# A change to a kernel

A Trainium2 kernel in raw Bass. Each change is traced through the code before it is run; then its result is given, and at the end why.

## The inputs

From the reference program:

~~~python
D_MODEL = 1024
BATCH = 1
SEQ = 256
DEPTH = 1
RET_HEADS = 8
RET_HEAD_DIM = 64
RET_WIDTH = RET_HEADS * RET_HEAD_DIM
RET_CHUNK = 128
MLA_HEADS = 8
MLA_NOPE_DIM = 64
MLA_ROPE_DIM = 32
MLA_V_DIM = 64
MLA_Q_RANK = 256
MLA_KV_RANK = 128
MLA_WIDTH = MLA_HEADS * MLA_V_DIM
MIX_WIDTH = RET_WIDTH + MLA_WIDTH
IN_WIDTH = 4 * RET_WIDTH + MLA_Q_RANK + MLA_KV_RANK + MLA_ROPE_DIM
D_FF = 2816
CONV_WIDTH = 3
Q_BLOCK = 128
ROPE_BASE = 10000.0
EPS = 1e-6
ATTN_GROUPS = ((128, 1), (512, 4), (2048, 16))
ATTN_HEADS_PER_GROUP = 8
ATTN_HEAD_DIM = 64
ATTN_BLOCK = 128
N_ATTN_HEADS = len(ATTN_GROUPS) * ATTN_HEADS_PER_GROUP
ATTN_QKV_WIDTH = 3 * N_ATTN_HEADS * ATTN_HEAD_DIM
ATTN_OUT = ATTN_HEADS_PER_GROUP * ATTN_HEAD_DIM
GLA_HEADS = 4
GLA_DK = D_MODEL // 2
GLA_DV = D_MODEL
GLA_HK = GLA_DK // GLA_HEADS
GLA_HV = GLA_DV // GLA_HEADS
GLA_GATE_RANK = 16
GLA_TAU = 16.0
GLA_CHUNK = 64
D_FF_2 = 4 * D_MODEL
N_BRANCHES = 2
D_IN = sum(_IN_SIZES)
def setup_inputs(seed=0):
    out = dict(first_inputs(seed))
    for name, value in second_inputs(seed + 1).items():
        if name != "x":
            out[name + "_2"] = value
    return out
def setup_inputs(seed=0):
    import zlib
    import numpy as np
    out = dict(_drawn_inputs(seed))
    spreads = {}
    factors = {'ret_gn_w': 5.306,
     'mla_q_norm_w': 8.0,
     'mla_kv_norm_w': 8.0,
     'ffn_norm_w': 3.346,
     'conv_b': 6.606,
     'norm1_g_2': 3.893,
     'attn_q_norm_g_2': 8.0,
     'attn_k_norm_g_2': 8.0,
     'gla_gate_bias_2': 4.11,
     'gla_out_norm_g_2': 8.0,
     'branch_gate_bias_2': 4.026,
     'norm2_g_2': 3.252}
    for name, (base, spread) in spreads.items():
        noise = np.random.default_rng([zlib.crc32(name.encode()), seed]).standard_normal(out[name].shape)
        drawn = base * np.exp(spread * noise) if base else spread * noise
        out[name] = __import__('jax').numpy.asarray(drawn.astype(out[name].dtype))
    for name, factor in factors.items():
        out[name] = (out[name] * factor).astype(out[name].dtype)
    return out
~~~

## The kernel

This version passes the check below. Parts that the changes do not touch are left out, as marked.

~~~python
from collections import namedtuple
from contextlib import ExitStack
import numpy as np
import concourse.bass as bass
from concourse import mybir
P = 128
F32 = mybir.dt.float32
F32R = mybir.dt.float32r
I32 = mybir.dt.int32
ALU = mybir.AluOpType
ACT = mybir.ActivationFunctionType
AX = mybir.AxisListType
TOKENS, D = 256, 1024
TT = TOKENS // P
KT = D // P
EPS = 1e-6
RAW, RING = 3, 4
HALF = 1024
RH, RD = 8, 64
RW = RH * RD
MH, NOPE, PE_D, MV = 8, 64, 32, 64
QK = NOPE + PE_D
# ... lines 23 to 25 left out
AH, AG, AD = 8, 3, 64
DIL = (1, 4, 16)
GH, GK, GV = 4, 128, 256
# ... lines 29 to 39 left out
VEC = {}
# ... lines 41 to 57 left out
def constants():
# ... lines 59 to 72 left out
    for a in range(TT):
        keys = (a + 1) * P
        d = a * P + i[:, None] - np.arange(keys)[None, :]
        for g, dil in enumerate(DIL):
            ok = (d >= 0) & (d % dil == 0) & (d <= P * dil)
            at = C_DIL + 3 * P * a + g * keys
            t[:, at:at + keys] = np.where(ok, 0.0, NEG)
# ... lines 80 to 83 left out
    t[:, C_LEVEL + LEVELS * P:C_END] = np.eye(P)
    return t
M_FF1 = 16
M_IN2 = M_FF1 + 3 * CH1
# ... lines 88 to 90 left out
M_BR = M_GATE + 8
M_OUT2 = M_BR + 6
M_FF2 = M_OUT2 + 4
# ... lines 94 to 100 stand in the diff
MAGIC = 1.5 * 2 ** 23
ROOT_GUESS = 0x5F3759DF
def slab_table(w):
# ... lines 104 to 107 left out
    w_in, w_in_2 = w.w_in[0], w.w_in_2[0]
    one = chunk(w_in, 2048, 2464) + chunk(w_in, 0, 512) + chunk(w_in, 512, 1024)
    one += [(rows(w.w_uq[0], 0, 2, 0, 768), 768, 0), (rows(w.w_ukv[0], 0, 1, 0, 1024), 512, 0)]
    one += chunk(w_in, 1024, 1536) + chunk(w_in, 1536, 2048)
    mixer = chunk(w.w_out[0], 0, 512) + chunk(w.w_out[0], 512, 1024)
    one += [mixer[n] for n in (0, 2, 1, 3)]
    assert len(one) == M_FF1
    two = chunk(w_in_2, GQ0, GQ0 + 512) + chunk(w_in_2, GK0, GK0 + 512)
    two += [(rows(w_in_2, 0, KT, GA0, GA0 + 16), 64, 0)]
    two += chunk(w_in_2, GV0, GV0 + 512) + chunk(w_in_2, GV0 + 512, GV0 + 1024)
    for g in range(AG):
        for part in range(3):
            two += chunk(w_in_2, part * AW + g * 512, part * AW + g * 512 + 512)
    for c in (GR0, GR0 + 512):
        two += chunk(w_in_2, c, c + 512)
    for c in range(GG0, GG0 + 2048, 256):
        two += [(rows(w_in_2, 0, KT, c, c + 256), HALF, 256)]
    for c in (0, 512):
        two += [(rows(w.w_attn_branch_2[0], 0, 4, c, c + 512), HALF, 512)]
        two += [(rows(w.w_gla_branch_2[0], 0, KT, q, q + 256), HALF, 256) for q in (c, c + 256)]
# ... lines 128 to 130 left out
    return {**dict(enumerate(one)), **{M_IN2 + n: t for n, t in enumerate(two)}}
def ffn_columns(m):
    if m < M_IN2:
# ... lines 134 to 140 stand in the diff
    "trig_arg trig latent_scaled latents_turned latents_hi latents_lo "
    "mla_q_ready mla_k_ready mla_q_turned mla_k_turned mla_qT mla_kT mla_scores mla_masked mla_max mla_exp "
    "mla_turned mla_pt mla_pv mla_o "
    "ret_roped ret_q_turned ret_k_turned ret_qT ret_kT ret_scores ret_masked ret_o_head ret_copied "
# ... lines 145 to 155 left out
def two_blocks_kernel(nc, w, consts, out):
    with ExitStack() as ctx:
# ... lines 158 to 160 left out
        raw = sb("raw", [P, RAW, 2 * HALF])
        w_hi = sb("w_hi", [P, RING, HALF], F32R)
        w_lo = sb("w_lo", [P, RING, HALF], F32R)
        h_hi = sb("h_hi", [P, KT, TOKENS], F32R)
        h_lo = sb("h_lo", [P, KT, TOKENS], F32R)
# ... lines 166 to 171 left out
        heads_newton = sb("heads_newton", [P, 2, 16])
        st = sb("stats", [P, 96])
        arena = sb("arena", [P, 26016])
# ... lines 175 to 180 stand in the diff
        def area(at, *dims):
            n = 1
            for d in dims:
                n *= d
            v = arena[:, at:at + n]
            if len(dims) == 2:
                return v.rearrange("p (a b) -> p a b", b=dims[1])
            if len(dims) == 3:
                return v.rearrange("p (a b c) -> p a b c", b=dims[1], c=dims[2])
            if len(dims) == 4:
                return v.rearrange("p (a b c d) -> p a b c d", b=dims[1], c=dims[2], d=dims[3])
            return v
        def column(name, k=0):
            r = VEC[name][0] + k
            return vec[:, r:r + 1]
        def flat(v):
            return v.rearrange("p a b -> p (a b)")
        def raw_half(r, half, size, cols):
            if not cols:
                return raw[:, r, half * size:(half + 1) * size]
            c = cols // 2
            return raw[:, r, 0:2 * size].rearrange("p (k c) -> p k c", c=cols)[:, :, half * c:(half + 1) * c]
        def pair(c, width=512):
            return bank[:, 2 * (c % 2):2 * (c % 2) + 2, 0:width]
        xn = area(0, TT, D)
        proj = area(4096, TT, 2464)
        causal = area(9024, 3 * P)
        decay = area(9408, RH, 3 * P)
        q_tok = area(12480, TT, MH, QK)
        k_tok = area(14016, TT, MH, QK)
        kv = area(15552, TT, MH, NOPE + MV)
        mqT = area(17600, MH, TOKENS)
        mkT = area(19648, MH, TOKENS)
        rqT = area(21696, RH // 2, TOKENS)
        rkT = area(22720, RH // 2, TOKENS)
# ... lines 216 to 221 stand in the diff
        pos_i = area(25664, TT)
        pos_f = area(25666, TT)
        invf = area(25668, 48)
# ... lines 225 to 264 left out
        def _(sp):
            def load_slab(slot, m, dst, src):
                if not isinstance(m, int) or m >= RAW:
                    sp.wait_ge(s.lo_done, m * 2 - 2 * RAW + 2)
                sp.dma_start(dst, src).then_inc(raw_in[slot], 16)
            def load(m):
                src = table[m][0]
                _, k, c = src.shape
                load_slab(m % RAW, m, raw[:, m % RAW, 0:k * c].rearrange("p (k c) -> p k c", c=c), src)
            def load_ffn(m0, i, src):
# ... lines 275 to 290 stand in the diff
            load_ffn(M_FF1, None, up[:, :, 0:256])
            load_ffn(M_FF1 + 1, None, up[:, :, FF1:FF1 + 256])
            with sp.Fori(0, CH1 // 2) as i:
                for e in range(2):
                    m = M_FF1 + 2 + 3 * e
# ... lines 296 to 299 left out
            load(M_IN2)
            sp.wait_ge(s.mm_done, 2 * M_FF1)
            sp.dma_start(fw, w.final_norm_w.rearrange("(o d) -> o d", o=1).to_broadcast([P, D])).then_inc(s.fw_in, 16)
            sp.dma_start(gate_up[0:16, :], w.gla_gate_up_2[0]).then_inc(s.gate_up_in, 16)
            sp.dma_start(levels, consts[:, C_LEVEL:C_END].rearrange("p (l c) -> p l c", c=P)).then_inc(s.levels_in, 16)
            for m in range(M_IN2 + 1, M_IN2 + 5):
                load(m)
            sp.wait_ge(s.x_added, 1)
            sp.dma_start(dil, consts[:, C_DIL:C_LEVEL]).then_inc(s.dil_in, 16)
# ... lines 309 to 319 left out
            for a in range(TT):
                sp.wait_ge(s.x_added, 2 + a)
                sp.dma_start(out[0].rearrange("(a p) d -> a p d", p=P)[a], x[:, a, :]).then_inc(s.out_stored, 16)
            sp.wait_ge(s.out_stored, 16 * TT)
        @block.gpsimd
        def _(gp):
            steps = 0
            def link(ins):
                nonlocal steps
                steps += 1
                ins.then_inc(s.pool_chain, 1)
                gp.wait_ge(s.pool_chain, steps)
# ... lines 332 to 343 left out
        def _(pe):
# ... lines 345 to 348 left out
            LAST = "last"
# ... lines 350 to 376 left out
            def chunk_rows(n, c, width, lhs, ready=None, halves=(0, 1, 2, 3), kn=2, free=None):
                if halves == LAST:
                    last_halves(n + 2, width, (4, 6), kn, lhs, [[(pair(c, width)[:, a], 0, width)] for a in range(TT)],
                                ready)
                    return
                for e in halves:
                    if e == 0:
                        pe.wait_ge(acc_free[c % 2], c // 2 if free is None else free)
                    half_rows(n + e, width, kn * e, kn, lhs, [[(pair(c, width)[:, a], 0, width)] for a in range(TT)],
                              e == 0, e == KT // kn - 1, ready)
# ... lines 387 to 398 left out
            def turn_x(src, added, banks=(4, 5, 6, 7)):
                for a in range(TT):
                    added(a)
                    for k in range(KT):
                        ins = turn(bank[:, banks[k // 2], k % 2 * TOKENS + a * P:k % 2 * TOKENS + (a + 1) * P],
                                   src[:, a, k * P:(k + 1) * P])
                        if a == 1 and k % 2 == 1:
                            ins.then_inc(s.x_turned, 1)
# ... lines 407 to 414 left out
                    if k % 2 == 1 or k == count - 1:
                        ins.then_inc(done, 1)
# ... lines 417 to 430 stand in the diff
                half_rows(12 + k, 768, k, 1, al, [[(bank[:, UQ_BANKS[a], :], 0, 512),
                                                   (bank[:, UQ_BANKS[a] + 1, 0:256], 512, 768)] for a in range(TT)],
# ... lines 433 to 436 left out
            chunk_rows(16, 7, 512, h, halves=(0, 1), free=2)
            pe.wait_ge(s.acc_free1, 3)
# ... lines 439 to 446 stand in the diff
            for hd in range(MH):
                for a in range(TT):
                    at = hd % 2 * TOKENS + a * P
                    ins = turn(bank[0:QK, 4 + hd // 2, at:at + P], q_tok[:, a, hd, :])
                if hd % 2:
                    ins.then_inc(s.mla_q_turned, 1)
            chunk_rows(20, 8, 512, h, halves=(0,))
            pe.wait_ge(s.mla_k_ready, 1)
            for hd in range(MH):
                if hd % 2 == 0:
                    pe.wait_ge(s.mla_qT, hd // 2 + 1)
                for a in range(TT):
                    at = hd % 2 * TOKENS + a * P
                    ins = turn(bank[0:QK, 4 + hd // 2, at:at + P], k_tok[:, a, hd, :])
                if hd % 2:
                    ins.then_inc(s.mla_k_turned, 1)
            chunk_rows(20, 8, 512, h, halves=(1,))
# ... lines 464 to 505 left out
            pe.wait_ge(s.ret_masked, RH)
# ... lines 507 to 531 left out
            pe.wait_ge(s.mla_masked, MH)
# ... lines 533 to 535 left out
            for c in range(2):
                chunk_rows(26 + 2 * c, C_OUT + c, 512, al,
                           lambda k: pe.wait_ge(s.mixed_lo, k // 2 + 1) if k % 2 == 0 else None,
                           halves=(2, 3) if c == 0 else LAST)
            turn_x(xn, lambda a: pe.wait_ge(s.x_scaled, a + 1))
# ... lines 541 to 570 left out
            turn_x(x, lambda a: pe.wait_ge(s.x_tiles, 2 + a), IN2_BANKS)
# ... lines 572 to 591 left out
            pe.wait_ge(s.gate_up_in, 16)
# ... lines 593 to 720 left out
            turn_x(x, lambda a: pe.wait_ge(s.x_tiles, 4) if a == 0 else pe.wait_ge(s.acc_free0, 19))
# ... lines 722 to 740 left out
        def _(act):
            chain = [0]
            def link(ins):
                chain[0] += 1
                ins.then_inc(s.act_chain, 1)
# ... lines 746 to 753 stand in the diff
                dst = w_hi[:, n % RING, 0:size]
                if cols:
                    dst = dst.rearrange("p (k c) -> p k c", c=cols // 2)
                nc.scalar.copy(dst, raw_half(m % RAW, half, size, cols)).then_inc(s.hi_done, 1)
            def hi(*ns, i=None):
                for n in ns:
                    _, size, cols = table[n // 2] if n // 2 in table else (None, HALF, ffn_columns(n // 2))
                    split_hi(n, size, cols, i)
            def evacuate(dst, src, c, mm, func=ACT.Copy, rms=None):
                act.wait_ge(s.mm_done, mm)
                if rms is None:
                    ins = nc.scalar.activation(dst, src, func)
                else:
                    for a in range(TT):
                        ins = nc.scalar.activation(dst[:, a], src[:, a], func, scale=st[:, rms + a:rms + a + 1])
                ins.then_inc(acc_free[c % 2], 1)
            def mean_squares():
                for a in range(TT):
                    ins = nc.scalar.activation(xn[:, a, :], x[:, a, :], ACT.Square, scale=D ** -0.5,
                                               accum_out=st[:, a:a + 1])
                ins.then_inc(s.ssq, 1)
            def turned_hi(dst, at, count, turned, before, gain, done, banks=(4, 5, 6, 7)):
                for k in range(count):
                    if k % 2 == 0:
                        act.wait_ge(turned, before + k // 2 + 1)
                    ins = nc.scalar.activation(dst[:, at + k, :], bank[:, banks[k // 2], k % 2 * 256:k % 2 * 256 + 256],
                                               ACT.Copy, scale=gain(k))
# ... lines 781 to 792 stand in the diff
            for a in range(TT):
                nc.scalar.activation(xn[:, a, 0:QR], proj[:, a, 2048:2304], ACT.Square, scale=QR ** -0.5,
                                     accum_out=st[:, 4 + a:5 + a])
            for a in range(TT):
# ... lines 797 to 809 stand in the diff
                evacuate(q_tok[:, a].rearrange("p h c -> p (h c)"),
                         flat(bank[:, UQ_BANKS[a]:UQ_BANKS[a] + 2, :])[:, 0:MH * QK], 3 + a, 14)
            hi(18)
            for a in range(TT):
                evacuate(kv[:, a].rearrange("p h c -> p (h c)"), flat(bank[:, UKV_BANKS[a]:UKV_BANKS[a] + 2, :]), 5 + a, 16)
            hi(19, 20, 21)
            for b in range(2):
                act.wait_ge(s.ret_q_turned, b + 1)
                nc.scalar.copy(flat(rqT[:, 2 * b:2 * b + 2, :]), bank[:, 4 + b, :]).then_inc(s.ret_qT, 1)
            hi(22, 23)
            evacuate(proj[:, :, 1024:1536], pair(7), 7, 20, rms=2)
            for r in range(4):
                act.wait_ge(s.mla_q_turned, r + 1)
                nc.scalar.activation(flat(mqT[0:QK, 2 * r:2 * r + 2, :]), bank[0:QK, 4 + r, :], ACT.Copy,
                                     scale=QK ** -0.5).then_inc(s.mla_qT, 1)
            hi(24, 25, 26, 27)
            evacuate(proj[:, :, 1536:2048], pair(8), 8, 24, ACT.Silu, rms=2)
            nc.scalar.activation(st[:, 95:96], column("ones"), ACT.Exp)
            act.wait_ge(s.ret_o_head, RH)
            nc.scalar.copy(proj[:, :, 0:512], bank[:, 6:8, :]).then_inc(s.ret_copied, 1)
            for hd in range(MH + 1):
                if hd == 2:
                    act.wait_ge(s.ret_centred, 1)
                    nc.scalar.activation(xn[:, :, 0:512], proj[:, :, 0:512], ACT.Square,
                                         scale=RD ** -0.5).then_inc(s.ret_sq, 1)
# ... lines 835 to 844 left out
                if hd >= 1:
# ... lines 846 to 848 left out
                    nc.scalar.copy(pT[:, (hd - 1) % 2, :], bank[:, 6, 0:3 * P]).then_inc(s.mla_pt, 1)
# ... lines 850 to 852 left out
            turned_hi(a_hi, 4, 4, s.mixed_turned, 2, lambda k: column("ones", k), s.mixed_hi)
# ... lines 854 to 856 left out
            for half in range(2):
                for a in range(TT):
                    if half == 1:
                        act.wait_ge((s.x_tiles, s.acc_free0)[a], (1, 6)[a])
                    cols = slice(half * 512, half * 512 + 512)
                    at = a + 10 * half
                    ins = nc.scalar.activation(xn[:, a, cols], x[:, a, cols], ACT.Square, scale=D ** -0.5,
# ... lines 864 to 870 stand in the diff
                    bias, scale = VEC["conv_b"][0] + t, CW2 + t
                    ins = nc.scalar.activation(
# ... lines 873 to 875 left out
                        scale=vec[:, bass.ds(j * 2 + scale, 1)] if not isinstance(j, int) else
                        vec[:, 2 * j + scale:2 * j + scale + 1])
                ins.then_inc(s.taps, 1)
            def ff1_chunk(j, e, mm, split1, split2, split3):
# ... lines 880 to 888 left out
                nc.scalar.copy(flat(a_hi[:, 2 * e:2 * e + 2, :]), act1[:, e, :]).then_inc(s.act_hi_done, 1)
                split3()
            n1 = 2 * M_FF1
# ... lines 892 to 898 left out
            ff1_chunk(CH1 - 2, 1, b + 6, lambda: hi(b + 8, b + 9), lambda: hi(b + 10, b + 11), lambda: hi(b + 12, b + 13))
            ff1_chunk(CH1 - 1, 0, b + 12, lambda: hi(b + 14, b + 15), lambda: hi(b + 16, b + 17),
# ... lines 901 to 907 stand in the diff
            mean_squares()
            hi(n2 + 6, n2 + 7)
            act.wait_ge(s.inverse_rms, 2)
            evacuate(gqk[:, 0], pair(C_GLA), C_GLA, n2 + 4, rms=8)
            hi(n2 + 8, n2 + 9, n2 + 10, n2 + 11)
            evacuate(gqk[:, 1], pair(C_GLA + 1), C_GLA + 1, n2 + 8, rms=8)
            hi(n2 + 12, n2 + 13)
            evacuate(ga, pair(C_GLA + 2, 16), C_GLA + 2, n2 + 10, rms=8)
            hi(n2 + 14, n2 + 15, n2 + 16, n2 + 17)
            evacuate(gv[:, :, 0:512], pair(C_GLA + 3), C_GLA + 3, n2 + 14, rms=8)
            act.wait_ge(s.gla_turned, 2)
            nc.scalar.activation(gqT.rearrange("p (b h) t -> p b (h t)", b=2), bank[:, 4:6, :], ACT.Copy,
                                 scale=GK ** -0.5).then_inc(s.gla_qT, 1)
            hi(n2 + 18, n2 + 19, n2 + 20, n2 + 21)
            evacuate(gv[:, :, 512:1024], pair(C_GLA + 4), C_GLA + 4, n2 + 18, rms=8)
# ... lines 923 to 932 left out
            def level_decay(t):
                act.wait_ge(s.gla_diff, t + 1)
                link(nc.scalar.activation(z, z, ACT.Abs))
                nc.scalar.activation(z, z, ACT.Exp, scale=-1.0 / 16).then_inc(s.gla_e, 1)
            def heads_out(t):
# ... lines 938 to 940 left out
                nc.scalar.activation(dst.rearrange("p (b k) t -> p b (k t)", b=2), bank[:, 6:8, :], ACT.Copy,
                                     scale=column(("attn_q_norm_g_2", "attn_k_norm_g_2")[t % 3])).then_inc(s.att_T, 1)
            for t in range(3 * AG + 2):
# ... lines 944 to 949 left out
                else:
                    dst = av[:, :, g * 512:g * 512 + 512] if part == 2 else a_tok[:, part]
                    evacuate(dst, pair(C_ATT + t), C_ATT + t, n + 4, rms=8)
                    if part < 2:
# ... lines 954 to 958 left out
                        nc.scalar.activation(asq, a_tok[:, part], ACT.Square, scale=AD ** -0.5).then_inc(
# ... lines 960 to 964 left out
            for a in range(TT):
                act.wait_ge(s.gla_o, a + 1)
                nc.scalar.copy(go[:, a, :], flat(bank[:, 4 + 2 * a:6 + 2 * a, :])).then_inc(s.gla_go, 1)
# ... lines 968 to 983 left out
            def weights_back(u, part):
# ... lines 985 to 988 left out
                nc.scalar.copy(ppT[:, u % 2, 3 * P * part:3 * P * (part + 1)], bank[:, 6, 0:3 * P]).then_inc(s.att_pt, 1)
# ... lines 990 to 1001 left out
            turned_hi(a_hi, 4, 4, s.go_turned, 0, lambda k: column("gla_out_norm_g_2", k % 2), s.go_hi)
            turned_hi(a_hi, 0, 4, s.oa_turned, 0, lambda k: 1.0, s.oa_hi, (6, 7))
            turned_hi(a_hi, 8, 4, s.go_turned, 2, lambda k: column("gla_out_norm_g_2", k % 2), s.go_hi)
            n = 2 * M_BR
            def mixed_hi(q):
                act.wait_ge(s.mix_ready, q + 1)
                nc.scalar.copy(flat(h_hi[:, 2 * q:2 * q + 2, :]), mix[:, 0, q % 2, :]).then_inc(s.mix_hi, 1)
# ... lines 1009 to 1014 left out
            hi(n + 10, n + 11, n + 12, n + 13)
            mixed_hi(2)
# ... lines 1017 to 1023 stand in the diff
                nc.scalar.activation(relu2[:, e, :], bank[:, e, :], ACT.Relu).then_inc(s.up_relu, 1)
                split1()
                act.wait_ge(s.up_square, j + 1)
                nc.scalar.copy(flat(a_hi[:, 2 * e:2 * e + 2, :]), square2[:, e, :]).then_inc(s.up_hi, 1)
# ... lines 1028 to 1040 left out
        def _(dve):
            chain = [0]
            def link(ins):
                chain[0] += 1
                ins.then_inc(s.dve_chain, 1)
                dve.wait_ge(s.dve_chain, chain[0])
            def lo(*ns, i=None):
                for n in ns:
                    _, size, cols = table[n // 2] if n // 2 in table else (None, HALF, ffn_columns(n // 2))
                    dve.wait_ge(s.hi_done, n + 1 if i is None else i * 12 + n + 1)
                    dst, h = w_lo[:, n % RING, 0:size], w_hi[:, n % RING, 0:size].bitcast(F32)
                    if cols:
                        dst = dst.rearrange("p (k c) -> p k c", c=cols // 2)
                        h = h.rearrange("p (k c) -> p k c", c=cols // 2)
                    nc.vector.tensor_tensor(dst, raw_half(n // 2 % RAW, n % 2, size, cols), h, ALU.subtract).then_inc(
                        s.lo_done, 1)
# ... lines 1057 to 1060 left out
            def inverse_root(v, src=None, done=None, count=None):
# ... lines 1062 to 1064 left out
                for step in range(3):
                    link(nc.vector.scalar_tensor_tensor(t, y, -0.5, v, ALU.mult, ALU.mult))
                    link(nc.vector.tensor_tensor(t, t, y, ALU.mult))
                    ins = nc.vector.scalar_tensor_tensor(y if step < 2 else v, t, 1.5, y, ALU.add, ALU.mult)
                    if step < 2 or done is None:
                        link(ins)
# ... lines 1071 to 1076 left out
            def turned_lo(dst, dst_hi, at, count, hi_done, before, gain, done, banks=(4, 5, 6, 7)):
                for k in range(count):
                    if k % 2 == 0:
                        dve.wait_ge(hi_done, before + k // 2 + 1)
                    ins = nc.vector.scalar_tensor_tensor(
                        dst[:, at + k, :], bank[:, banks[k // 2], k % 2 * 256:k % 2 * 256 + 256], gain(k),
# ... lines 1083 to 1122 stand in the diff
                for t in range(2):
                    ins = nc.vector.tensor_scalar(angle[:, t, a, :], invf, pos_f[:, a:a + 1], None, ALU.mult)
            link(ins)
            for t, turn_ in enumerate((0.25, 0.0)):
                ins = nc.vector.tensor_scalar(turns[:, t], angle[:, t], 0.15915494309189535, turn_, ALU.mult, ALU.add)
            link(ins)
# ... lines 1129 to 1158 stand in the diff
                ins = nc.vector.tensor_copy(k_tok[:, a, :, 0:NOPE], kv[:, a, :, 0:NOPE])
            ins.then_inc(s.mla_k_ready, 1)
            lo(20, 21)
# ... lines 1162 to 1165 left out
            for r in range(4):
                dve.wait_ge(s.mla_k_turned, r + 1)
                nc.vector.tensor_copy(flat(mkT[0:QK, 2 * r:2 * r + 2, :]), bank[0:QK, 4 + r, :]).then_inc(s.mla_kT, 1)
            lo(24)
            dve.wait_ge(s.consts_in, 32)
            for hd in range(RH):
# ... lines 1172 to 1212 left out
            for hd in range(MH):
# ... lines 1214 to 1216 left out
                else:
                    dve.wait_ge(s.ret_o_head, RH - 1 + hd)
                nc.vector.tensor_tensor(sT[:, hd % 2, :], bank[:, 4 + hd % 2, 0:3 * P], causal, ALU.add).then_inc(
# ... lines 1220 to 1237 left out
            turned_lo(a_lo, a_hi, 4, 4, s.mixed_hi, 2, lambda k: column("ones", k), s.mixed_lo)
            lo(31)
            def add_chunk(c, first, mm):
                dve.wait_ge(s.mm_done, mm)
                xc = x[:, :, 512 * (c - first):512 * (c - first) + 512]
                nc.vector.tensor_tensor(xc, pair(c), xc, ALU.add).then_inc(acc_free[c % 2], 1)
            lo(32, 33)
            add_chunk(C_OUT, C_OUT, 30)
            def add_tile(c, first, a, count, done):
                dve.wait_ge((s.tile_done, s.mm_done)[a], count)
                xc = x[:, a, 512 * (c - first):512 * (c - first) + 512]
                nc.vector.tensor_tensor(xc, pair(c)[:, a], xc, ALU.add).then_inc(done, 1)
            add_tile(C_OUT + 1, C_OUT, 0, 1, s.x_tiles)
            add_tile(C_OUT + 1, C_OUT, 1, 32, s.acc_free0)
            dve.wait_ge(s.ssq, 3)
            link(nc.vector.tensor_tensor(st[:, 2:4], st[:, 0:2], st[:, 10:12], ALU.add))
# ... lines 1254 to 1260 stand in the diff
            def convolve(j, e, v):
                dve.wait_ge(s.taps, j * 2 + v + 1)
                for f in range(2):
                    u, y = bank[:, 2 * e + v, f * 256:f * 256 + 256], conv[:, v, e, f * 256:f * 256 + 256]
                    ins = nc.vector.scalar_tensor_tensor(y[:, 1:256], u[:, 0:255], tap(j, CW1 + 22 * v + f), y[:, 1:256],
                                                         ALU.mult, ALU.add)
                ins.then_inc(s.tap1, 1)
                dve.wait_ge(s.tap1, j * 2 + v + 1)
                for f in range(2):
                    u, y = bank[:, 2 * e + v, f * 256:f * 256 + 256], conv[:, v, e, f * 256:f * 256 + 256]
                    ins = nc.vector.scalar_tensor_tensor(y[:, 2:256], u[:, 0:254], tap(j, CW0 + 22 * v + f), y[:, 2:256],
                                                         ALU.mult, ALU.add)
                ins.then_inc((s.gate_conv, s.val_conv)[v], 1)
            def ff1_chunk(j, e, split1, split2, split3):
# ... lines 1275 to 1282 left out
                nc.vector.tensor_tensor(flat(a_lo[:, 2 * e:2 * e + 2, :]), act1[:, e, :],
                                        flat(a_hi[:, 2 * e:2 * e + 2, :]).bitcast(F32), ALU.subtract).then_inc(
# ... lines 1285 to 1297 left out
            def add_down(nth, mm, done, inverse_ms=None):
                for a in range(TT):
                    dve.wait_ge((s.tile_done, s.mm_done)[a], (nth, mm)[a])
                    y = flat(bank[:, 4 + 2 * a:6 + 2 * a, :])
                    if inverse_ms is None:
                        ins = nc.vector.tensor_tensor(x[:, a, :], y, x[:, a, :], ALU.add)
                    else:
# ... lines 1305 to 1316 stand in the diff
            lo(n2 + 4, n2 + 5)
            dve.wait_ge(s.ssq, 5)
# ... lines 1319 to 1327 left out
            link(nc.vector.memset(resets, 1.0))
            nc.vector.memset(resets.rearrange("p (n t) -> p n t", t=P)[:, :, 0:1], 0.0)
            dve.wait_ge(s.gla_soft, 1)
            link(nc.vector.scalar_tensor_tensor(z, z, 0.0, soft, ALU.min, ALU.subtract))
            link(nc.vector.tensor_tensor_scan(run, resets, z, 0.0, ALU.mult, ALU.add))
            nc.vector.memset(g_in, 0.0)
            nc.vector.tensor_copy(r_row, bank[:, 4, TOKENS:2 * TOKENS])
            def level_distance(t):
# ... lines 1336 to 1343 left out
                nc.vector.tensor_tensor(d, r, r[:, :, b // 2 - 1:b // 2].to_broadcast([P, GH * TOKENS // b, b]),
                                        ALU.subtract).then_inc(s.gla_diff, 1)
# ... lines 1346 to 1352 left out
            dve.wait_ge(s.levels_in, 16)
            for t in range(3 * AG + 2):
# ... lines 1355 to 1367 left out
                heads = t < 3 * AG and t % 3 < 2
                if heads:
# ... lines 1370 to 1374 left out
                    nc.vector.tensor_reduce(v, asq.rearrange("p a (h c) -> p a h c", c=AD), AX.X,
                                            ALU.add).then_inc(s.att_ms, 1)
# ... lines 1377 to 1407 left out
            dve.wait_ge(s.dil_in, 16)
            for u in range(2 * AH):
# ... lines 1410 to 1415 left out
                nc.vector.tensor_tensor(p[:, u % 2, 0:keys], src, dil[:, 3 * P * a:3 * P * a + keys],
                                        ALU.add).then_inc(s.att_masked, 1)
# ... lines 1418 to 1445 left out
            def mixed(q, mm):
# ... lines 1447 to 1453 left out
                nc.vector.tensor_tensor(mix[:, 0, q % 2, :], mix[:, 0, q % 2, :], mix[:, 1, q % 2, :],
                                        ALU.add).then_inc(s.mix_ready, 1)
                dve.wait_ge(s.mix_hi, q + 1)
                nc.vector.tensor_tensor(flat(h_lo[:, 2 * q:2 * q + 2, :]), mix[:, 0, q % 2, :],
                                        flat(h_hi[:, 2 * q:2 * q + 2, :]).bitcast(F32), ALU.subtract).then_inc(s.mix_lo, 1)
# ... lines 1459 to 1467 left out
            lo(*range(n + 16, n + 20))
            add_chunk(C_OUT2, C_OUT2, 2 * M_OUT2 + 4)
# ... lines 1470 to 1476 stand in the diff
            nc.vector.reciprocal(st[:, 2:4], st[:, 2:4])
            def ff2_chunk(j, e, split1, split2):
# ... lines 1479 to 1483 left out
                nc.vector.tensor_tensor(flat(a_lo[:, 2 * e:2 * e + 2, :]), square2[:, e, :],
                                        flat(a_hi[:, 2 * e:2 * e + 2, :]).bitcast(F32), ALU.subtract).then_inc(
# ... lines 1486 to 1498 left out
def kernel(**inputs):
# ... lines 1500 to 1502 left out
    arrays, aps = {}, {}
    vectors = {name: np.asarray(inputs[name]).reshape(-1) for name in VEC if name != "ones"}
# ... lines 1505 to 1511 stand in the diff
        arrays[f"in_{name}"] = a
        aps[name] = nc.dram_tensor(f"in_{name}", a.shape, mybir.dt.from_np(a.dtype), kind="ExternalInput").ap()
# ... lines 1514 to 1519 left out
~~~

## The check

Each version is built for the chip and then run in the instruction-level simulator with its race detector on. The run must end, and the outputs must be finite and agree with the reference within bounds. A version can fail by a data race, a semaphore race, a deadlock, NaN or inf, wrong values, a read of memory that it has not written, or a refusal by the build. The simulator fills memory that was never written with NaN and refuses most reads of bytes that still belong to an earlier tile.

## Change 1, to the kernel above

~~~diff
--- before.py
+++ after.py
@@ -94,7 +94,7 @@
 M_END = M_FF2 + 2 * CH2
 C_OUT, C_GLA, C_ATT, C_R = 9, 11, 16, 25
 C_GATE, C_BR, C_OUT2 = 27, 31, 35
-PARTS = ("x", "positions", "w_in", "w_uq", "w_ukv", "w_out", "w_up", "w_down", "final_norm_w", "w_in_2",
+PARTS = ("x", "x_turned", "positions", "w_in", "w_uq", "w_ukv", "w_out", "w_up", "w_down", "final_norm_w", "w_in_2",
          "gla_gate_up_2", "w_attn_branch_2", "w_gla_branch_2", "w_out_2", "w_ff_up_2", "w_ff_down_2", "vectors")
 Parts = namedtuple("Parts", PARTS)
 TWO_PI = (6.28125, 0.0019350051879882812, 3.0199159819e-07)
@@ -134,7 +134,7 @@
         return 0 if m == M_IN2 - 1 or m >= M_FF1 + 2 and (m - M_FF1 - 2) % 3 == 2 else 256
     return 0 if m == M_END - 1 or (m > M_FF2 and (m - M_FF2) % 2 == 0) else 256
 SEMAPHORES = (
-    "x_in ident_in pos_in consts_in vecs_in fw_in gate_up_in levels_in dil_in out_stored "
+    "x_in first_x0 first_x1 first_x2 first_x3 first_w0 first_w1 first_w2 act_warm ident_in pos_in consts_in vecs_in fw_in gate_up_in levels_in dil_in out_stored "
     "hi_done lo_done mm_done acc_free0 acc_free1 "
     "act_chain dve_chain pool_chain "
     "ssq inverse_rms x_scaled x_turned h_hi_done h_lo_done x_added x_tiles tile_done "
@@ -175,6 +175,8 @@
         s = Semaphores(*[ctx.enter_context(nc.semaphore(n)) for n in SEMAPHORES])
         raw_in = [ctx.enter_context(nc.semaphore(f"raw_in{r}")) for r in range(RAW)]
         acc_free = (s.acc_free0, s.acc_free1)
+        first_x = (s.first_x0, s.first_x1, s.first_x2, s.first_x3)
+        first_w = (s.first_w0, s.first_w1, s.first_w2)
         table = slab_table(w)
         IN2_BANKS = (0, 1, 4, 5)
         UQ_BANKS, UKV_BANKS = (2, 4), (6, 0)
@@ -216,6 +218,8 @@
         sT = area(23744, 2, 3 * P)
         pT = area(24512, 2, 3 * P)
         rope_tmp = area(0, 2, RH * RD // 2)
+        gain0 = area(17600, KT)
+        xT = area(17600 + KT, KT, TOKENS)
         r_row = area(2048, TOKENS)
         angle = area(25280, 2, TT, 48)
         turns = area(25472, 2, TT, 48)
@@ -275,16 +279,24 @@
                 m = m0 if i is None else i * 6 + m0
                 k = src.shape[1]
                 load_slab(m0 % RAW, m, raw[:, m0 % RAW, :].rearrange("p (k c) -> p k c", k=k), src)
+            for q in range(4):
+                at = 0 if q == 0 else KT + 2 * q * TOKENS
+                end = KT + 2 * (q + 1) * TOKENS
+                sp.dma_start(arena[:, 17600 + at:17600 + end], w.x_turned[:, at:end]).then_inc(first_x[q], 16)
+                sp.dma_start(raw[:, q // 2, q % 2 * 832:q % 2 * 832 + 832].rearrange("p (k c) -> p k c", c=416),
+                             table[q // 2][0][:, q % 2 * 2:q % 2 * 2 + 2]).then_inc(raw_in[1] if q == 3 else first_w[q], 16)
+            load(2)
+            sp.dma_start(x[:], w.x[0].rearrange("(a p) d -> p a d", p=P)).then_inc(s.x_in, 16)
+            load(3)
             sp.dma_start(ident[:], consts[:, C_IDENT:C_IDENT + P]).then_inc(s.ident_in, 16)
-            sp.dma_start(x[:], w.x[0].rearrange("(a p) d -> p a d", p=P)).then_inc(s.x_in, 16)
-            load(0)
-            load(1)
             sp.dma_start(pos_i.bitcast(I32), w.positions).then_inc(s.pos_in, 16)
             sp.dma_start(invf, consts[:, C_INVF:C_INVF + 48]).then_inc(s.pos_in, 16)
-            load(2)
+            load(4)
+            load(5)
+            load(6)
             sp.dma_start(causal, consts[:, C_CAUSAL:C_CAUSAL + 3 * P]).then_inc(s.consts_in, 16)
             sp.dma_start(decay, consts[:, C_DECAY:C_DIL].rearrange("p (h c) -> p h c", h=RH)).then_inc(s.consts_in, 16)
-            for m in range(3, M_FF1):
+            for m in range(7, M_FF1):
                 load(m)
             up = w.w_up[0].rearrange("(k p) c -> p k c", p=P)
             down = w.w_down[0].rearrange("(n k p) c -> n p k c", k=2, p=P)
@@ -417,14 +429,14 @@
             h, al = (h_hi, h_lo), (a_hi, a_lo)
             def h_ready(norm):
                 return lambda k: pe.wait_ge(s.h_lo_done, 4 * norm + k // 2 + 1) if k % 2 == 0 else None
-            pe.wait_ge(s.ident_in, 16)
-            turn_x(x, lambda a: pe.wait_ge(s.x_in, 16))
             ready = h_ready(0)
             chunk_rows(0, 0, 416, h, ready)
             chunk_rows(4, 1, 512, h)
+            chunk_rows(8, 2, 512, h, halves=(0, 1))
+            pe.wait_ge(s.ident_in, 16)
             pe.wait_ge(s.latent_scaled, 1)
             turn_tiles(3, lambda a, k: proj[:, a, 2048 + k * P:2176 + k * P], s.latents_turned)
-            chunk_rows(8, 2, 512, h)
+            chunk_rows(8, 2, 512, h, halves=(2, 3))
             pe.wait_ge(s.latents_lo, 2)
             pe.wait_ge(s.acc_free1, 1)
             for k in range(2):
@@ -439,8 +451,10 @@
             pe.wait_ge(s.acc_free0, 3)
             pe.wait_ge(s.ret_roped, 1)
             turn_tiles(4, lambda a, k: proj[:, a, k * P:(k + 1) * P], s.ret_q_turned, (4, 5))
+            chunk_rows(16, 7, 512, h, halves=(2,))
+            pe.wait_ge(s.ret_roped, 2)
             turn_tiles(4, lambda a, k: proj[:, a, 512 + k * P:640 + k * P], s.ret_k_turned, (6, 7))
-            chunk_rows(16, 7, 512, h, halves=(2, 3))
+            chunk_rows(16, 7, 512, h, halves=(3,))
             pe.wait_ge(s.mla_q_ready, 1)
             pe.wait_ge(s.ret_qT, 2)
             pe.wait_ge(s.ret_kT, 2)
@@ -746,8 +760,10 @@
                 act.wait_ge(s.act_chain, chain[0])
             def split_hi(n, size, cols, i=None):
                 m, half = n // 2, n % 2
-                if half == 0:
-                    landed = 16 * (m // RAW + 1)
+                if n < 3:
+                    act.wait_ge(first_w[n], 16)
+                elif half == 0 or n == 3:
+                    landed = 16 * (m // RAW + (m % RAW > 0))
                     act.wait_ge(raw_in[m % RAW], landed if i is None else i * 32 + landed)
                 if i is not None or n >= RING:
                     act.wait_ge(s.mm_done, n - RING + 1 if i is None else i * 12 + n - RING + 1)
@@ -781,12 +797,19 @@
                     if k % 2 == 1 or k == count - 1:
                         ins.then_inc(done, 1)
             nc.scalar.dma_start(vec[:], w.vectors).then_inc(s.vecs_in, 16)
-            hi(0)
-            act.wait_ge(s.vecs_in, 16)
-            turned_hi(h_hi, 0, KT, s.x_turned, 0, lambda k: column("attn_norm_w", k), s.h_hi_done)
-            hi(1, 2, 3)
+            act.wait_ge(s.act_warm, 1)
+            nc.scalar.copy(st[:, 95:96], st[:, 94:95])
+            for q in range(4):
+                if q > 0:
+                    act.wait_ge(first_x[q], 16)
+                    for k in (2 * q, 2 * q + 1):
+                        ins = nc.scalar.activation(h_hi[:, k, :], xT[:, k, :], ACT.Copy, scale=gain0[:, k:k + 1])
+                    ins.then_inc(s.h_hi_done, 1)
+                hi(q)
+            hi(4, 5)
+            act.wait_ge(s.x_in, 16)
             mean_squares()
-            hi(4, 5, 6, 7)
+            hi(6, 7)
             act.wait_ge(s.inverse_rms, 1)
             evacuate(proj[:, :, 2048:2464], pair(0, 416), 0, 4, rms=2)
             act.wait_ge(s.acc_free0, 1)
@@ -797,13 +820,15 @@
                 ins = nc.scalar.activation(xn[:, a, QR:QR + KVR], proj[:, a, 2304:2432], ACT.Square,
                                            scale=KVR ** -0.5, accum_out=st[:, 6 + a:7 + a])
             ins.then_inc(s.ssq, 1)
-            hi(8, 9, 10, 11)
+            hi(8, 9, 10)
+            evacuate(proj[:, :, 0:512], pair(1), 1, 8, rms=2)
+            hi(11)
             turned_hi(a_hi, 0, 3, s.latents_turned, 0,
                       lambda k: column("mla_q_norm_w", k) if k < 2 else column("mla_kv_norm_w"), s.latents_hi)
-            evacuate(proj[:, :, 0:512], pair(1), 1, 8, rms=2)
+            hi(12)
             act.wait_ge(s.trig_arg, 1)
             nc.scalar.activation(angle, angle, ACT.Sin).then_inc(s.trig, 1)
-            hi(12, 13, 14, 15)
+            hi(13, 14, 15)
             evacuate(proj[:, :, 512:1024], pair(2), 2, 12, rms=2)
             hi(16, 17)
             for a in range(TT):
@@ -864,7 +889,7 @@
                                                accum_out=st[:, at:at + 1])
             ins.then_inc(s.ssq, 1)
             hi(34, 35)
-            turned_hi(h_hi, 0, KT, s.x_turned, 4, lambda k: column("ffn_norm_w", k), s.h_hi_done)
+            turned_hi(h_hi, 0, KT, s.x_turned, 0, lambda k: column("ffn_norm_w", k), s.h_hi_done)
             def taps(j, e, v):
                 for f in range(2):
                     t = 22 * v + f
@@ -901,7 +926,7 @@
                       lambda: hi(b + 18, b + 19))
             n2 = 2 * M_IN2
             hi(n2 + 2, n2 + 3)
-            turned_hi(h_hi, 0, KT, s.x_turned, 8, lambda k: column("norm1_g_2", k), s.h_hi_done, IN2_BANKS)
+            turned_hi(h_hi, 0, KT, s.x_turned, 4, lambda k: column("norm1_g_2", k), s.h_hi_done, IN2_BANKS)
             mean_squares()
             hi(n2 + 4, n2 + 5)
             act.wait_ge(s.x_added, 1)
@@ -1017,7 +1042,7 @@
             hi(n + 14, n + 15)
             mixed_hi(3)
             hi(*range(n + 16, n + 24))
-            turned_hi(h_hi, 0, KT, s.x_turned, 12, lambda k: column("norm2_g_2", k), s.h_hi_done)
+            turned_hi(h_hi, 0, KT, s.x_turned, 8, lambda k: column("norm2_g_2", k), s.h_hi_done)
             mean_squares()
             def ff2_chunk(j, e, mm, split1, split2):
                 act.wait_ge(s.mm_done, mm)
@@ -1083,40 +1108,49 @@
                         dst_hi[:, at + k, :].bitcast(F32), ALU.mult, ALU.subtract)
                     if k % 2 == 1 or k == count - 1:
                         ins.then_inc(done, 1)
-            def rotate(t, heads, width, lane):
+            def rotate(t, heads, width, lane, a):
                 half = width // 2
-                for a in range(TT):
-                    x1, x2 = t[:, a, :, 0:half], t[:, a, :, half:width]
-                    cos, sin = [angle[:, f, a, lane:lane + half].rearrange("p (o f) -> p o f", o=1).to_broadcast(
-                        [P, heads, half]) for f in range(2)]
-                    t1, t2 = [rope_tmp[:, f, 0:heads * half].rearrange("p (h f) -> p h f", f=half) for f in range(2)]
-                    nc.vector.tensor_tensor(t1, x1, sin, ALU.mult)
-                    nc.vector.tensor_tensor(t2, x2, sin, ALU.mult)
-                    nc.vector.tensor_tensor(x1, x1, cos, ALU.mult)
-                    link(nc.vector.tensor_tensor(x2, x2, cos, ALU.mult))
-                    nc.vector.tensor_tensor(x1, x1, t2, ALU.subtract)
-                    ins = nc.vector.tensor_tensor(x2, x2, t1, ALU.add)
-                    if a == 0:
-                        link(ins)
-                return ins
-            lo(0)
+                x1, x2 = t[:, a, :, 0:half], t[:, a, :, half:width]
+                cos, sin = [angle[:, f, a, lane:lane + half].rearrange("p (o f) -> p o f", o=1).to_broadcast(
+                    [P, heads, half]) for f in range(2)]
+                t1, t2 = [rope_tmp[:, f, 0:heads * half].rearrange("p (h f) -> p h f", f=half) for f in range(2)]
+                nc.vector.tensor_tensor(t1, x1, sin, ALU.mult)
+                nc.vector.tensor_tensor(t2, x2, sin, ALU.mult)
+                nc.vector.tensor_tensor(x1, x1, cos, ALU.mult)
+                link(nc.vector.tensor_tensor(x2, x2, cos, ALU.mult))
+                nc.vector.tensor_tensor(x1, x1, t2, ALU.subtract)
+                return nc.vector.tensor_tensor(x2, x2, t1, ALU.add)
+            nc.vector.memset(st[:, 94:95], 0.0).then_inc(s.act_warm, 1)
+            for q in range(4):
+                if q == 0:
+                    dve.wait_ge(s.first_x0, 16)
+                    for k in range(2):
+                        ins = nc.vector.tensor_scalar(h_hi[:, k, :], xT[:, k, :], gain0[:, k:k + 1], None, ALU.mult)
+                    link(ins)
+                else:
+                    dve.wait_ge(s.h_hi_done, q)
+                for k in (2 * q, 2 * q + 1):
+                    ins = nc.vector.scalar_tensor_tensor(h_lo[:, k, :], xT[:, k, :], gain0[:, k:k + 1],
+                                                         h_hi[:, k, :].bitcast(F32), ALU.mult, ALU.subtract)
+                ins.then_inc(s.h_lo_done, 1)
+                lo(q)
             dve.wait_ge(s.vecs_in, 16)
             fn, n1g = VEC["final_norm_w"][0], VEC["norm1_g_2"][0]
             nc.vector.tensor_tensor(vec[:, n1g:n1g + KT], vec[:, n1g:n1g + KT], vec[:, fn:fn + KT], ALU.mult)
             nc.vector.tensor_scalar(column("attn_q_norm_g_2"), column("attn_q_norm_g_2"), AD ** -0.5, None, ALU.mult)
-            turned_lo(h_lo, h_hi, 0, KT, s.h_hi_done, 0, lambda k: column("attn_norm_w", k), s.h_lo_done)
-            lo(1, 2, 3)
+            lo(4, 5)
             dve.wait_ge(s.ssq, 1)
             inverse_root(st[:, 2:4], st[:, 0:2], s.inverse_rms, 1)
-            lo(4, 5, 6, 7)
+            lo(6, 7)
             dve.wait_ge(s.ssq, 2)
             inverse_root(st[:, 4:8])
+            lo(8)
             for a in range(TT):
                 nc.vector.tensor_scalar(proj[:, a, 2048:2304], proj[:, a, 2048:2304], st[:, 4 + a:5 + a], None, ALU.mult)
                 ins = nc.vector.tensor_scalar(proj[:, a, 2304:2432], proj[:, a, 2304:2432], st[:, 6 + a:7 + a], None,
                                               ALU.mult)
             ins.then_inc(s.latent_scaled, 1)
-            lo(8, 9)
+            lo(9)
             dve.wait_ge(s.pos_in, 32)
             link(nc.vector.tensor_copy(pos_f, pos_i.bitcast(I32)))
             for a in range(TT):
@@ -1129,30 +1163,41 @@
             angle_f, turns_f = area(25280, 4 * 48), area(25472, 4 * 48)
             link(nc.vector.tensor_scalar(turns_f, turns_f, MAGIC, None, ALU.add))
             link(nc.vector.tensor_scalar(turns_f, turns_f, MAGIC, None, ALU.subtract))
+            lo(10)
             for part in TWO_PI:
                 link(nc.vector.scalar_tensor_tensor(angle_f, turns_f, -part, angle_f, ALU.mult, ALU.add))
             link(nc.vector.tensor_scalar(angle[:, 0], angle[:, 0], 1.5707963267948966, None, ALU.add))
             nc.vector.tensor_scalar(angle_f, angle_f, 3.1415925, -3.1415925, ALU.min, ALU.max).then_inc(s.trig_arg, 1)
-            lo(10, 11)
+            lo(11)
             turned_lo(a_lo, a_hi, 0, 3, s.latents_hi, 0,
                       lambda k: column("mla_q_norm_w", k) if k < 2 else column("mla_kv_norm_w"), s.latents_lo)
-            lo(12, 13)
+            lo(12)
             dve.wait_ge(s.trig, 1)
-            link(rotate(proj[:, :, 2432:2464].rearrange("p a (h c) -> p a h c", h=1), 1, PE_D, 32))
+            key_pe = proj[:, :, 2432:2464].rearrange("p a (h c) -> p a h c", h=1)
+            link(rotate(key_pe, 1, PE_D, 32, 0))
+            link(rotate(key_pe, 1, PE_D, 32, 1))
+            lo(13)
             for a in range(TT):
                 nc.vector.tensor_copy(k_tok[:, a, :, NOPE:QK], proj[:, a, 2432:2464].rearrange(
                     "p (o c) -> p o c", o=1).to_broadcast([P, MH, PE_D]))
-            lo(14, 15)
+            lo(14)
+            ret_q, ret_k = [proj[:, :, c:c + 512].rearrange("p a (h c) -> p a h c", c=RD) for c in (0, 512)]
             dve.wait_ge(s.acc_free1, 1)
-            link(rotate(proj[:, :, 0:512].rearrange("p a (h c) -> p a h c", c=RD), RH, RD, 0))
-            lo(16, 17)
+            link(rotate(ret_q, RH, RD, 0, 0))
+            lo(15, 16)
+            rotate(ret_q, RH, RD, 0, 1).then_inc(s.ret_roped, 1)
+            lo(17)
+            dve.wait_ge(s.ret_roped, 1)
             dve.wait_ge(s.acc_free0, 2)
-            rotate(proj[:, :, 512:1024].rearrange("p a (h c) -> p a h c", c=RD), RH, RD, 0).then_inc(s.ret_roped, 1)
+            link(rotate(ret_k, RH, RD, 0, 0))
+            lo(18)
+            rotate(ret_k, RH, RD, 0, 1).then_inc(s.ret_roped, 1)
             dve.wait_ge(s.acc_free1, 2)
             dve.wait_ge(s.acc_free0, 3)
-            dve.wait_ge(s.ret_roped, 1)
-            rotate(q_tok[:, :, :, NOPE:QK], MH, PE_D, 32).then_inc(s.mla_q_ready, 1)
-            lo(18, 19)
+            dve.wait_ge(s.ret_roped, 2)
+            link(rotate(q_tok[:, :, :, NOPE:QK], MH, PE_D, 32, 0))
+            lo(19)
+            rotate(q_tok[:, :, :, NOPE:QK], MH, PE_D, 32, 1).then_inc(s.mla_q_ready, 1)
             dve.wait_ge(s.acc_free1, 3)
             dve.wait_ge(s.acc_free0, 4)
             for a in range(TT):
@@ -1254,7 +1299,7 @@
             inverse_root(st[:, 2:4])
             scale_x(0)
             scale_x(1)
-            turned_lo(h_lo, h_hi, 0, KT, s.h_hi_done, 4, lambda k: column("ffn_norm_w", k), s.h_lo_done)
+            turned_lo(h_lo, h_hi, 0, KT, s.h_hi_done, 3, lambda k: column("ffn_norm_w", k), s.h_lo_done)
             lo(34, 35)
             def tap(j, row):
                 return vec[:, 2 * j + row:2 * j + row + 1] if isinstance(j, int) else vec[:, bass.ds(j * 2 + row, 1)]
@@ -1305,12 +1350,12 @@
                         ins = nc.vector.scalar_tensor_tensor(x[:, a, :], y, inverse_ms[a], x[:, a, :], ALU.mult, ALU.add)
                     ins.then_inc(done, 1)
             add_down(2, 2 * M_IN2, s.x_tiles)
-            turned_lo(h_lo, h_hi, 0, KT, s.h_hi_done, 8, lambda k: column("norm1_g_2", k), s.h_lo_done, IN2_BANKS)
+            turned_lo(h_lo, h_hi, 0, KT, s.h_hi_done, 7, lambda k: column("norm1_g_2", k), s.h_lo_done, IN2_BANKS)
             lo(n2 + 2, n2 + 3)
             dve.wait_ge(s.ssq, 4)
             inverse_root(st[:, 2:4], st[:, 0:2])
             dve.wait_ge(s.fw_in, 16)
-            dve.wait_ge(s.x_turned, 12)
+            dve.wait_ge(s.x_turned, 8)
             for a in range(TT):
                 ins = nc.vector.scalar_tensor_tensor(x[:, a, :], x[:, a, :], st[:, 2 + a:3 + a], fw, ALU.mult, ALU.mult)
             ins.then_inc(s.x_added, 1)
@@ -1470,7 +1515,7 @@
             lo(n + 20, n + 21)
             add_tile(C_OUT2 + 1, C_OUT2, 0, 3, s.x_tiles)
             add_tile(C_OUT2 + 1, C_OUT2, 1, 2 * M_OUT2 + 8, s.acc_free0)
-            turned_lo(h_lo, h_hi, 0, KT, s.h_hi_done, 12, lambda k: column("norm2_g_2", k), s.h_lo_done)
+            turned_lo(h_lo, h_hi, 0, KT, s.h_hi_done, 11, lambda k: column("norm2_g_2", k), s.h_lo_done)
             lo(n + 22, n + 23)
             dve.wait_ge(s.ssq, 6)
             link(nc.vector.tensor_scalar(st[:, 2:4], st[:, 0:2], EPS, None, ALU.add))
@@ -1505,7 +1550,9 @@
     vectors["ones"] = np.ones(4 * P, np.float32)
     for name in ("attn_q_norm_g_2", "attn_k_norm_g_2"):
         vectors[name] = np.tile(vectors[name], 2)
-    laid_out = {"positions": np.asarray(inputs["positions"]).reshape(TT, P).T,
+    turned = np.asarray(inputs["x"])[0].T.reshape(KT, P, TOKENS).transpose(1, 0, 2).reshape(P, KT * TOKENS)
+    laid_out = {"x_turned": np.concatenate([vectors["attn_norm_w"].reshape(KT, P).T, turned], axis=1),
+                "positions": np.asarray(inputs["positions"]).reshape(TT, P).T,
                 "vectors": np.concatenate([vectors[name].reshape(-1, P) for name in VEC]).T}
     for name in PARTS:
         a = np.ascontiguousarray(laid_out.get(name, inputs.get(name)))
~~~

### Trace

1. Hunks in diff order.
- PARTS gains `x_turned`. SEMAPHORES gains `first_x0..3`, `first_w0..2` and `act_warm`.
- `gain0 = area(17600, KT)` covers words 17600..17608. `xT` covers 17608..19656, over `mqT` and the first 8 words of `mkT`.
- SP: four x_turned pieces interleave with the four halves of slabs 0 and 1, then `load(2)`, x, `load(3)`, ident, positions, loads 4..6 and constants.
- PE: the first `turn_x` goes. Chunks 2 and 7 are split around the turns, and `ret_roped` is waited at 1 and 2.
- ACT: `split_hi` gets new thresholds. The start copies from xT, `vecs_in` is no longer waited, and hi calls move. `x_turned` bases become 0, 4, 8.
- DVE: `rotate` handles one tile per call. Its new start computes h_hi tiles 0 and 1 and all of h_lo. `h_hi_done` bases become 3, 7, 11, and the `x_turned` wait becomes 8.
- Host: `x_turned` is gain followed by the transposed x.

2. Host layout. `x[0].T.reshape(8,128,256).transpose(1,0,2)` puts feature k*128+p at partition p, block k. With 8 gain columns in front the width is 2056. The pieces are 0..520, 520..1032, 1032..1544 and 1544..2056, so tile k starts at 8+256k, as `xT` reads it. Gain block k matches `column("attn_norm_w", k)`. The values agree.

3. Slab counts. Pieces q=0,1 fill slot 0 at 0:832 and 832:1664; q=2,3 fill slot 1. These are the halves `raw_half` reads with size 832. Slot 0 gets no raw_in increment from slab 0, so slab 3 is the first 16: `16*(1+0)=16`. Slot 1 gets 16 at q=3, and n=3 waits 16. Slab 4 waits `16*(1+1)=32`, slab 6 `16*2=32` and slab 15 `16*5=80` (slabs 3, 6, 9, 12, 15). Two slabs per slot and trip keep `i*32`. The counts hold.

4. Does SP block? `load(3)` waits lo_done ≥ 2, `load(4)` 4, `load(5)` 6, `load(6)` 8. lo(0..3) need only first pieces. hi(4) needs mm_done ≥ 1, from h_lo tiles 0 and 1 plus lo(0). Position loads come before the wait for 4. SP can progress.

5. Normalisation counts. ACT raises `h_hi_done` at q=1,2,3, total 3, and each later `turned_hi` adds 4, giving bases 3, 7, 11. DVE raises `h_lo_done` four times, so PE's `4 * norm` stands. `x_turned` starts without the removed transpose: 0, 4, 8, and the DVE wait before x is rescaled is 8. All agree.

6. First data, DVE side. DVE waits `s.first_x0`, reads gain0 and xT tiles 0 and 1, writes h_hi tiles 0 and 1, and links before reading them back. For q=1 it waits h_hi_done ≥ 1, which ACT raises after its own `first_x[1]` wait, so tiles 2 and 3 are covered. The `tensor_scalar` operands are SBUF with a [P,1] scalar, which is legal.

7. First data, ACT side. Who orders gain0 for ACT? `gain0` is written only by the q=0 transfer, signalled on `first_x0`. ACT waits `act_warm` ≥ 1, which DVE raises at its memset, before `dve.wait_ge(s.first_x0, 16)`. ACT then runs `hi(0)`, whose only data wait is `first_w[0]`. At q=1 it waits `first_x[1]`, then runs `activation(h_hi[:, 2, :], xT[:, 2, :], ACT.Copy, scale=gain0[:, 2:3])`. That reads word 17602, inside the q=0 piece, and no `first_x0` wait comes first. The `if q > 0` leaves q=0 out.

8. Can another signal carry it? hi(0) has no mm_done wait since n < RING, and nothing from DVE after its `first_x0` wait reaches ACT before q=1. The remaining link is that q=0 and q=1 were issued by SP in that order. The Trainium skill's DMA page says that completion is not FIFO per issuing engine, and that an author's ordering is each transfer's own completion semaphore. The same page makes a semaphore increment land after earlier writes of that SDMA engine. Both transfers cover 128 partitions on 16 engines, so silicon may well deliver gain0 in time. In the semaphore graph the read and write remain unordered.

9. Vectors. ACT drops `vecs_in`. Its first vec read is the latent gain in `turned_hi`. DVE waits `vecs_in`, later raises `inverse_rms`, and ACT waits that before evacuating chunk 0. That path is closed, unlike gain0's.

10. x and aliases. ACT waits `x_in` before `mean_squares`; DVE's uses follow `ssq`. The mqT write follows `mla_q_turned`, which depends on DVE work long after the last xT read. Word st[:, 94] is written by DVE and waited through act_warm.

11. Reordered middle. PE issues n=8,9, then waits latent_scaled. DVE does lo(8), latent scaling and lo(9), then lo(10) and lo(11). ACT's hi(11) needs mm_done ≥ 8; the latent copy needs the turns after n=9. hi(12) needs 9 and precedes Sin; DVE passes lo(12) before waiting `trig`. No cycle.

12. Rotations. ret_q tile 0 is linked and tile 1 raises ret_roped to 1, which DVE waits before reusing rope_tmp. ret_k tile 1 raises it to 2, waited before q_tok. PE n=18 needs lo(18), issued before ret_k tile 1; hi(18) needs mm_done ≥ 15. n=19 needs lo(19), and hi(19) needs 16. hi(22) needs 19, which n=18 gives. Chunk 7 keeps banks 2 and 3 while turns use 4..7. This closes.

13. Weighing. Counts, layout and queue order close. The fault met first is ACT's read of gain0 at q=1 with no order to the q=0 transfer's write, present on every schedule as a missing edge. A detector that credits same-queue issue order between DMAs would let it through; values would then be right. The forecast is a data race on gain0, reported near the kernel's start.

Verdict before the run: it fails with a data race (chance of passing: 33 in 100).

### Result

The version passed the check.

## Why change 1 passed

A near version failed with a semaphore race:

~~~text
SemaphoreRace: Activation (I-4737) increments semaphore 130:h_hi_done from 1 to 2 and is not ordered after DVE (I-5941)'s wait for it >= 1, which can be met by DVE (I-5939) (incremented it to 1) and also by this update: on hardware the wait may pass after either.
~~~

From that version to this one:

~~~diff
--- before.py
+++ after.py
@@ -1127,6 +1127,7 @@
                     for k in range(2):
                         ins = nc.vector.tensor_scalar(h_hi[:, k, :], xT[:, k, :], gain0[:, k:k + 1], None, ALU.mult)
-                    ins.then_inc(s.h_hi_done, 1)
-                dve.wait_ge(s.h_hi_done, q + 1)
+                    link(ins)
+                else:
+                    dve.wait_ge(s.h_hi_done, q)
                 for k in (2 * q, 2 * q + 1):
                     ins = nc.vector.scalar_tensor_tensor(h_lo[:, k, :], xT[:, k, :], gain0[:, k:k + 1],
@@ -1299,5 +1300,5 @@
             scale_x(0)
             scale_x(1)
-            turned_lo(h_lo, h_hi, 0, KT, s.h_hi_done, 4, lambda k: column("ffn_norm_w", k), s.h_lo_done)
+            turned_lo(h_lo, h_hi, 0, KT, s.h_hi_done, 3, lambda k: column("ffn_norm_w", k), s.h_lo_done)
             lo(34, 35)
             def tap(j, row):
@@ -1350,5 +1351,5 @@
                     ins.then_inc(done, 1)
             add_down(2, 2 * M_IN2, s.x_tiles)
-            turned_lo(h_lo, h_hi, 0, KT, s.h_hi_done, 8, lambda k: column("norm1_g_2", k), s.h_lo_done, IN2_BANKS)
+            turned_lo(h_lo, h_hi, 0, KT, s.h_hi_done, 7, lambda k: column("norm1_g_2", k), s.h_lo_done, IN2_BANKS)
             lo(n2 + 2, n2 + 3)
             dve.wait_ge(s.ssq, 4)
@@ -1515,5 +1516,5 @@
             add_tile(C_OUT2 + 1, C_OUT2, 0, 3, s.x_tiles)
             add_tile(C_OUT2 + 1, C_OUT2, 1, 2 * M_OUT2 + 8, s.acc_free0)
-            turned_lo(h_lo, h_hi, 0, KT, s.h_hi_done, 12, lambda k: column("norm2_g_2", k), s.h_lo_done)
+            turned_lo(h_lo, h_hi, 0, KT, s.h_hi_done, 11, lambda k: column("norm2_g_2", k), s.h_lo_done)
             lo(n + 22, n + 23)
             dve.wait_ge(s.ssq, 6)
~~~

The most exposed place is the start, where two engines fill `h_hi`: DVE tiles 0 and 1, ACT the rest.

The near version let both raise `h_hi_done`, and DVE waited `q + 1`. ACT's q=1 work needs nothing from DVE's q=0 work. DVE's wait for 1, meant for its own increment, could therefore be met by ACT's. This is the pair in the message: I-4737 against the wait in I-5941 and DVE's increment in I-5939. DVE could then read its own tiles too early.

Now DVE's tiles go through `link(ins)` on `dve_chain`. Only ACT raises `h_hi_done`, DVE waits `q` for q=1..3, and the total of 3 gives the bases 3, 7 and 11. The rule, for `wait_ge` waits and increments that are all 1, as on `h_hi_done`: an increment that a wait did not count must be ordered after that wait or after the increments that the wait counted.

ACT's `gain0` read after `first_x[1]` is covered by a skill rule. The Trainium skill's DMA page makes each semaphore increment a strongly ordered write that lands after all earlier writes of that SDMA engine. The x_turned transfers share SP's queue and span 128 partitions, so 16 engines each. The full 16 on `first_x[1]` therefore implies that q=0's writes landed. That the checker credits this is likely; it reported nothing.

On a chip. No chip run of this version is shown, and a pass in the simulator leaves that open.

The trace in hindsight. Step 8 went wrong and step 13 rested on it. It quoted that a semaphore increment lands "after earlier writes of that SDMA engine" and noted "128 partitions on 16 engines", yet concluded that "the read and write remain unordered". It assumed that the warning about completion order covers every pair. The page's example is a later k = 1 transfer, which says nothing about the other 15 engines. The printed slices `arena[:, 17600 + at:17600 + end]` and `w.x_turned[:, at:end]` give 128 rows for both pieces, so a full later count covers the earlier piece. Step 13's "on every schedule" was false, and so was step 9's remark that gain0's path, unlike the vectors', is not closed.

Steps 5 and 6 had the right counts and saw the link. They also named ACT as the engine that raises `h_hi_done`, but did not say that a second raiser could meet DVE's wait, which is the point where the near version failed.

To carry over. When the first tiles of a buffer move to a second engine, check, for each wait on the shared semaphore, that every increment it does not count is ordered after the wait or after the increments that it counts. Before calling a read behind a later DMA's semaphore unordered, compare queue and engine count: a full later count covers earlier writes on the same engines.
